# A change to a kernel

A Trainium2 kernel in raw Bass. Each change is traced through the code before it is run; then its result is given, and at the end why.

## The inputs

From the reference program:

~~~python
D_MODEL = 1024
BATCH = 1
SEQ = 512
DEPTH = 2
GRID_W = 64
CTX_LEN = 256
MIX_WIDTH = D_MODEL
F_GROUPS = 4
F_CH = MIX_WIDTH // 2 // F_GROUPS
F_WIDTH = F_GROUPS * F_CH
H_DIFF = 4
DH = MIX_WIDTH // 2 // H_DIFF // 2
DV = 2 * DH
QK_WIDTH = H_DIFF * 2 * DH
ATT_WIDTH = H_DIFF * DV
F0 = 0
Q0 = F0 + F_WIDTH
K0 = Q0 + QK_WIDTH
V0 = K0 + QK_WIDTH
G0 = V0 + ATT_WIDTH
EVEN_IN = G0 + MIX_WIDTH
CONV_WIDTH = MIX_WIDTH
CONV_K = 3
ODD_IN = 4 * CONV_WIDTH
N_EVEN = (DEPTH + 1) // 2
N_ODD = DEPTH // 2
ROPE_BASE = 10000.0
Q_BLOCK = 128
EPS = 1e-6
ATTN_SCALE = DH ** -0.5
HEAD_DIM = 64
A_HEADS = 8
A_KV = 2
B_HEADS = 8
B_KV = 2
C_HEADS = 16
D_FF = 2816
WINDOW = 128
NA_KH = 8
NA_KW = 16
ROPE_THETA = 10000.0
EVEN_IN_2 = (A_HEADS + 2 * A_KV + B_HEADS + 2 * B_KV) * HEAD_DIM
EVEN_OUT = (A_HEADS + B_HEADS) * HEAD_DIM
ODD_IN_2 = 3 * C_HEADS * HEAD_DIM
ODD_OUT = C_HEADS * HEAD_DIM
NEG_INF = -1e30
_drawn_inputs = setup_inputs
def setup_inputs(seed=0):
    out = dict(first_inputs(seed))
    for name, value in second_inputs(seed + 1).items():
        if name != "x":
            out[name + "_2"] = value
    return out
def setup_inputs(seed=0):
    import zlib
    import numpy as np
    out = dict(_drawn_inputs(seed))
    spreads = {}
    factors = {'even_q_norm': 8.0,
     'even_k_norm': 8.0,
     'even_lambda_q1': 8.0,
     'even_subln': 6.927,
     'mix_norm_2': 2.692,
     'a_q_norm_2': 8.0,
     'a_k_norm_2': 8.0,
     'b_sink_2': 64.0,
     'c_rel_bias_2': 7.107}
    for name, (base, spread) in spreads.items():
        noise = np.random.default_rng([zlib.crc32(name.encode()), seed]).standard_normal(out[name].shape)
        drawn = base * np.exp(spread * noise) if base else spread * noise
        out[name] = __import__('jax').numpy.asarray(drawn.astype(out[name].dtype))
    for name, factor in factors.items():
        out[name] = (out[name] * factor).astype(out[name].dtype)
    return out
~~~

## The kernel

This version passes the check below. Parts that the changes do not touch are left out, as marked.

~~~python
import math
from contextlib import ExitStack
import concourse.bass as bass
from concourse import mybir
import numpy as np
P = 128
F32 = mybir.dt.float32
F32R = mybir.dt.float32r
ALU = mybir.AluOpType
ACT = mybir.ActivationFunctionType
AX = mybir.AxisListType
D = 1024
# ... lines 13 to 19 left out
NA_KW = 16
# ... lines 21 to 41 left out
assert all(n % RAW == 0 for _, n in SEGMENTS)
# ... lines 43 to 51 left out
CALLS = []
# ... lines 53 to 68 left out
NEAR = ((0, DH), (DH, P), (3 * DH, P), (5 * DH, DH))
NEAR_CHUNKS = (slice(0, 4, 3), slice(0, 2), slice(1, 3), slice(2, 4))
NEAR_VALUES = [[(0, 0, 2), (3, 0, 1), (1, 1, 2)], [(2, 2, 4), (1, 2, 3), (3, 3, 4)]]
def blocks(ap, first, step):
    block = ap[:, first:first + P]
# ... lines 74 to 84 left out
def build(nc, wstream, vecs, lams, xt, ctxt, cmat, rope, dft, wmask, nmask, nbias, out):
    with ExitStack() as ctx:
# ... lines 87 to 104 left out
        pb = ctx.enter_context(nc.psum_tensor("pb", [P, 8, 512], F32))
        ident, ones, bones, by_pairs, by_partners = (mat[:, i, :] for i in range(5))
        sq = [nb[:, 0, :], nb[:, 1, :]]
        acc, sd, rstd = nb[:, 2, :], nb[:, 3, :], nb[:, 4, :]
        HALF = TOK // 2
        def area(off, a, b):
            return ar[:, off:off + a * b].rearrange("p (a b) -> p a b", a=a)
        def flat(ap):
            return ap.rearrange("p a b -> p (a b)")
        def vcol(name, i=0):
            return vec[:, VEC[name] + i:VEC[name] + i + 1]
        HA = [area(0, KT, KEYS), area(KT * KEYS, KT, KEYS)]
        DFTN = [[area(14336 + 4096 * m + 2048 * s, 4, HALF) for s in range(2)] for m in range(2)]
        FAB = [[area(22528 + 2048 * b + 1024 * s, 4, 256) for s in range(2)] for b in range(2)]
        FU = [[area(26624 + 1024 * b + 512 * s, 1, TOK)[:, 0, :] for s in range(2)] for b in range(2)]
        DFTC = [area(28672 + 256 * s, 1, 256)[:, 0, :] for s in range(2)]
        KA = [area(14336 + 3072 * s, 4, KEYS) for s in range(2)]
        QA = [area(20480 + 2048 * s, 4, TOK) for s in range(2)]
        VA = [area(24576 + 3072 * s, 6, TOK) for s in range(2)]
        PTA = [[area(3072 * b + 1536 * s, 6, 2 * P) for s in range(2)] for b in range(2)]
        YA = [area(6144 + 4096 * s, KT, TOK) for s in range(2)]
        H = [area(4096 * s, KT, TOK) for s in range(2)]
        A_FFN = [area(8192 + JT * TOK * s, JT, TOK) for s in range(2)]
        YO = [area(8192 + 4096 * s, KT, TOK) for s in range(2)]
        E_Q = [[area(8192 + 6144 * g + 2048 * s, 4, TOK) for s in range(2)] for g in range(2)]
        E_K = [[area(8192 + 6144 * g + 4096 + 512 * s, 1, TOK)[:, 0, :] for s in range(2)] for g in range(2)]
        E_VP = [[ar[:, o:o + 8 * P].rearrange("p (s k c) -> p s k c", s=2, k=4)
                 for o in (8192 + 6144 * g + 5120, 20480 + 1024 * g)] for g in range(2)]
        E_PT = [[area(4096 * b + 2048 * s, 4, TOK) for s in range(2)] for b in range(2)]
        Y2 = [area(22528 + 4096 * s, KT, TOK) for s in range(2)]
        O_V = ar[:, 8192:17408].rearrange("p (z k q c) -> p z k q c", z=18, k=4, q=2)
        O_Y = [[ar[:, 8192 + 1024 * hp + TOK * s:8192 + 1024 * hp + TOK * (s + 1)] for hp in range(KT)] for s in range(2)]
        O_QK = [[[area(2048 * b + 1024 * w + 512 * s, 1, TOK)[:, 0, :] for s in range(2)]
                 for w in range(2)] for b in range(2)]
        O_PT = [[area((4096, 25600)[side] + 2048 * s, 4, TOK) for s in range(2)] for side in range(2)]
        O_H = [area(17408 + 4096 * s, KT, TOK) for s in range(2)]
        O_P = [tb[:, :, :].rearrange("p a b -> p (a b)")[:, 3 * P * i:3 * P * (i + 1)] for i in range(10)]
        def bias_buffer(hp):
            if hp % 2:
                return nb[:, 0:2, :].rearrange("p a b -> p (a b)")[:, 0:6 * P]
            return rt[:, 2:4, :].rearrange("p a b -> p (a b)")[:, 2 * P:8 * P]
        def pbuf(u):
            return tb[:, 3 * (u % 2):3 * (u % 2) + 3, :].rearrange("p a b -> p (a b)")
        fold = tiny[:, 56:64]
        ADA_PAIRS = (0, 0, 2, 1, 1, 1, 1, 1, 1, 1, 1, 1, 1, 1, 1, 1, 1)
        V_ORDER = (3, 4, 2, 5, 0, 1)
        SUMS_AT = (9, 13, 17, 20)
        def sum0(u):
            return tiny[:, 32 + u:33 + u]
# ... lines 154 to 159 stand in the diff
        SINK = 3 * P
        def late(v):
            return 2 if v < 14 else 3
        def pair_late(w):
            return [v for v in (w - 3, w - 2) if 0 <= v < 32 and v + late(v) == w]
        def half_side(w):
            return [s for s in (w - 6, w - 5, w - 4)
                    if 0 <= s < 32 and s + 2 + late(s) + (s > 0 and s % 4 == 0) == w]
        V_BANKS = (2, 2)
        PASSES = ((0, 0), (0, 1), (1, 0))
        HI_FIRST = ((0, 0), (1, 0), (0, 1))
        W = (w_hi, w_lo)
        OWN_HOME = {}
        def weights(part, n, t=0):
            if isinstance(t, int) and t == 0 and n in OWN_HOME:
                return ar[:, OWN_HOME[n] + GW * part:OWN_HOME[n] + GW * (part + 1)]
            return W[part][:, n % SPLIT, :]
        OWN_HOME.update({SPL0["odd2_out"] + 2 + i: 17408 + 2 * GW * i for i in range(4)})
        OUT_BANKS = (0, 1, 4, 5, 0, 1, 2, 3)
        OWN_HOME.update({SPL0["even_out"] + 2 + i: 14336 + 2 * GW * i for i in range(5)})
        OWN_HOME.update({SPL0["odd_in"] + 2 + i: 24576 + 2 * GW * i for i in range(2)})
        OWN_HOME.update({SPL0["gate_in"] + 2 + i: 22528 + 2 * GW * i for i in range(2)})
        ROT_BANKS = (4, 7)
        VA_BANKS = (0, 1, 2, 4, 5, 3)
        GAINS = ("q_g", "k_g", "aq_g", "ak_g")
        def gain_of(name, partner=False):
            c = 64 + GAINS.index(name) + (4 if partner else 0)
            return tiny[:, c:c + 1]
        def axial(ap):
            return ap.rearrange("p (h c x) -> p h x c", c=2, x=32)
        def rotated(c):
            return pb[:, ROT_BANKS[calls_before(c, "rope") % 2], :]
        RING0 = COUNT["ada0"] // RAW
        ADA0 = [b.rearrange("p a b -> p (a b)") for b in (raw[:, 0:2, :], raw[:, 2:4, :], tb[:, 4:8, :], rt[:, :, :])]
        s_ada0 = [sem(f"ada0_loaded{p}") for p in range(4)]
        s_raw = [sem(f"raw_loaded{i}") for i in range(RAW)]
        s_apart = sem("first_output_group_loaded")
        APART = rt[:, 0:2, :].rearrange("p a b -> p (a b)")
        def ring_count(g):
            return 16 * (g // RAW + 1 - RING0) - (16 if g % RAW == 0 and g >= RAW0["even_out"] else 0)
        s_hi, s_half = sem("w_hi_split"), sem("w_hi_half_split")
        s_still = sem("still_zero")
        s_split, s_first = sem("w_split"), sem("w_first_half_split")
        s_group = sem("groups_multiplied")
        s_ada = sem("ada_groups_multiplied")
        s_ev = sem("banks_evacuated")
        s_ld = {n: sem("loaded_" + n) for n in ("vec", "mat", "x", "ctx", "rope", "rope2", "dft", "dftc", "x2", "wmask", "lams",
                                                 "nmask")}
# ... lines 208 to 234 left out
        at = {n: sem("attn_" + n) for n in ("s", "mx", "e", "r", "p0", "p", "t", "hi", "lo", "o", "ob", "osq", "oss",
                                            "oln", "ors", "y", "yhi", "ylo", "dg", "oad", "c")}
        bt = {n: sem("attn2_" + n) for n in ("s", "mx", "e", "sink", "r", "p", "t", "hi", "lo", "o", "yhi", "ylo")}
        ct = {n: sem("attn3_" + n) for n in ("s", "mx", "e", "p", "t", "hi", "lo", "o", "yhi", "y0", "ylo", "qk_hi", "bm", "r")}
# ... lines 239 to 241 left out
        ns = {n: sem(f"norm_{n}") for n in ("sq", "acc", "ss", "ln", "rs", "t", "hi", "lo")}
# ... lines 243 to 255 left out
        def norm0(norm, what):
            def of(k):
                if k == "n6x":
                    return KT if what in ("hi", "lo") else 0
# ... lines 260 to 278 left out
        def _(sp):
# ... lines 280 to 318 left out
        def _(pool):
            pool.memset(still[:, :], 0.0).then_inc(s_still, 1)
            pool.wait_ge(s_still, 1)
            def split(g, n, t=0, guard=True, pairs=False, after=None):
                j = n % RAW
                src, hi, lo = raw[:, j, :], weights(0, n, t), weights(1, n, t)
                if pairs:
                    src = axial(src)
                    hi, lo = (w.rearrange("p (h x c) -> p h x c", x=32, c=2) for w in (hi, lo))
# ... lines 328 to 331 left out
                pool.tensor_scalar(hi, src, 1.0, 1.0, ALU.mult, ALU.mult).then_inc(s_hi, 1)
                pool.wait_ge(s_hi, t * RAW + (n + 1))
                pool.tensor_tensor(lo, src, hi.bitcast(F32), ALU.subtract).then_inc(s_split, 1)
# ... lines 335 to 367 left out
            def sinks(w):
                if w >= 16 + 4:
                    pool.wait_ge(bt["e"], 2 * (w - 4) + 2)
                else:
                    pool.wait_ge(bt["t"], 2 * (w - 4) + 2)
                for side in range(2):
                    h = 4 * side + (w % 16) // 4
                    pool.tensor_tensor(tb[:, P_ROWS[w % 4][side], SINK:SINK + 1], vcol("sink", h), still[:, 1:2],
                                       ALU.add).then_inc(bt["sink"], 1)
            def bias_mask(w):
                hp, j = divmod(w, 4)
                first, step = NEAR[j]
# ... lines 380 to 383 left out
                for side in range(2):
                    pool.tensor_tensor(in_two(O_P[2 * (w % 5) + side][:, 0:2 * P]),
                                       in_two(masks[:, 2 * P * j:2 * P * (j + 1)]),
                                       blocks(bias_buffer(hp), 3 * P * side + first - P * (j - 1), step),
                                       ALU.subtract).then_inc(ct["bm"], 1)
            for seg, groups in SEGMENTS:
# ... lines 390 to 425 left out
                if seg == "even2_out":
                    split(g0, n0)
                    for w in range(32):
# ... lines 429 to 433 left out
                        pool.wait_ge(bt["r"], w + 1)
                        for side in range(2):
                            p = tb[:, P_ROWS[w % 4][side], (0 if w < 16 else SINK - n):(n if w < 16 else SINK)]
                            pool.tensor_scalar(p, p, tiny[:, 40 + 2 * (w % 4) + side:41 + 2 * (w % 4) + side], 1.0,
                                               ALU.mult, ALU.mult).then_inc(bt["p"], 1)
# ... lines 439 to 441 left out
                if seg == "odd2_qk":
# ... lines 443 to 447 left out
                    pool.wait_ge(ns["lo"], norm0("n6", "lo") + KT)
# ... lines 449 to 472 left out
        def _(pe):
# ... lines 474 to 478 left out
            def group(bank, n, rhs, ready=None, t=0, kn=KT, k0=0, first=True, last=True,
                      middle=None):
                arrived(n, t)
                for k in range(kn):
# ... lines 483 to 486 left out
                    for i, (a, b) in enumerate(PASSES):
                        mm = pe.matmul(pb[:, bank, :], weights(a, n, t)[:, k * P:(k + 1) * P], rhs(b, k0 + k),
                                       start=(first and k == 0 and i == 0),
                                       stop=(last and k == kn - 1 and i == 2))
                mm.then_inc(s_group, 1)
            def side_by_side(many, tile_no, n, rhs, norm, halves=False):
# ... lines 493 to 496 left out
                for k in range(KT // 2):
                    h_ready(norm, "hi")(k)
# ... lines 499 to 518 left out
            def sum_squares_late(norm, bank=7):
                pe.wait_ge(ns["acc"], norm0(norm, "acc") + KT - 1)
                pe.matmul(pb[:, bank, :], ones, acc, start=True, stop=False)
                pe.wait_ge(ns["sq"], norm0(norm, "sq") + KT)
                pe.matmul(pb[:, bank, :], ones, sq[(KT - 1) % 2], start=False, stop=True).then_inc(ns["ss"], 1)
            def sum_squares(norm, bank=7, n=TOK):
                pe.wait_ge(ns["acc"], norm0(norm, "acc") + KT)
                pe.matmul(pb[:, bank, 0:n], ones, acc[:, 0:n], start=True, stop=True).then_inc(ns["ss"], 1)
            def h_ready(norm, part="lo"):
# ... lines 528 to 557 left out
            def fold_rows(src, bank):
                for q in range(4):
                    mm = pe.matmul(pb[:, bank, 8 * q:8 * q + 8], src[:, q * P:(q + 1) * P], fold, start=True, stop=True)
# ... lines 561 to 605 left out
            def qk_extra(c):
                _, _, gain, _, roped, n = CALLS[c]
# ... lines 608 to 676 left out
            def scores_a(u):
                h, t = divmod(u, 4)
# ... lines 679 to 681 left out
                for i, (a, b) in enumerate(PASSES):
                    for n0, n1, bank in ((0, TOK, 4), (TOK, KEYS, 5)):
                        for m in range(2):
                            rows = slice(64 * m, 64 * m + 64)
                            mm = pe.matmul(pb[:, bank + 2 * m, 0:n1 - n0], QA[a][rows, h, t * P:(t + 1) * P],
# ... lines 687 to 689 left out
            def turn_a(u):
                pe.wait_ge(at["p"], u + 1)
                for half in range(2):
                    if u == 14 and half == 1:
                        even_out_part(0, 2, 3)
                    if u >= 1:
                        pe.wait_ge(at["lo"], 2 * (u - 1) + half + 1)
# ... lines 697 to 702 left out
            def values_a(p, part):
                h, t0 = p // 2, 2 * (p % 2) * P
                if part == 0:
                    pe.wait_ge(at["lo"], 4 * p + 4)
# ... lines 707 to 714 left out
            def out_sums_a(h):
                pe.wait_ge(at["oad"], h + 1)
                pe.wait_ge(at["lo"], min(8 * h + 15, 32))
# ... lines 718 to 793 left out
            def ffn(name):
# ... lines 795 to 803 left out
                with pe.Fori(0, 2) as t:
                    for m in range(4):
                        bank_free(t0 + 44 + m, t * 4)
                        for c in range(3):
                            pe.wait_ge(ft["alo"], JT * i + min(8 * c + 8, JT))
                            group(m, n0 + 44 + 3 * m + c, lambda b, k: A_FFN[b][:, k, :], None, t * 12,
                                  kn=min(8, JT - 8 * c), k0=8 * c, first=(c == 0), last=(c == 2))
                if FFN_NEXT[name] == "n8":
                    sum_squares_late(FFN_NEXT[name])
            ffn("ffn0")
            def even2_tile(m):
                bank_free(TILE0["even2"] + m)
                def extras():
                    if m == 1:
                        sum_squares("n3", 5)
                    if 1 <= m <= 10:
                        qk_extra(12 + m - 1)
                group(m % 4, SPL0["even2"] + m, lambda b, k: H[b][:, k, :], h_ready("n3") if m == 0 else None,
                      middle=extras)
            for m in range(11):
                even2_tile(m)
            def turn_v(i):
                pe.wait_ge(s_ev, TILE0["even2"] + 11 + i)
                if i == 1:
                    pe.wait_ge(s_vlo, 4)
                for t in range(4):
                    mm = pe.transpose(pb[:, V_BANKS[i], t * P:(t + 1) * P], tb[:, 6 + i, t * P:(t + 1) * P], ident)
                mm.then_inc(s_vt, 1)
            def pair_b(w):
                return w // 16, (w % 16) // 4, w % 4
            def scores_b(w):
                g, i, j = pair_b(w)
                if 2 <= w < 18:
                    pe.wait_ge(bt["e"], 2 * (w - 2) + 2)
                elif w >= 18:
                    pe.wait_ge(bt["mx"], w - 1)
                lo, hi = (0, 4) if g == 0 else (chunks_of(j)[0], chunks_of(j)[-1] + 1)
                for q, (a, b) in enumerate(PASSES):
                    for side in range(2):
                        rows = slice(64 * side, 64 * side + 64)
                        mm = pe.matmul(pb[:, S_BANKS[w % 2][side], 0:(hi - lo) * P],
                                       E_Q[g][a][rows, i, j * P:(j + 1) * P], E_K[g][b][rows, lo * P:hi * P],
                                       start=(q == 0), stop=(q == 2))
                        if q == 2:
                            mm.then_inc(bt["s"], 1)
            def turn_b(w):
                g, i, j = pair_b(w)
                for side in range(2):
# ... lines 852 to 862 stand in the diff
            BANDED = [[(1, 0, 2), (0, 0, 2), (2, 1, 2)], [(2, 2, 4), (3, 2, 4), (1, 2, 3)]]
            def values_b(half, side):
                head = half // 2
                g = head // 4
                pe.wait_ge(bt["lo"], 4 * half + 2 + side + 1)
                if side == 0 and half % 2 == 0 and head >= 1:
                    pe.wait_ge(bt["ylo"], head)
                pieces = (BANDED if g else GLOBAL)[half % 2]
                for c, (k, q0, q1) in enumerate(pieces):
                    for q, (a, b) in enumerate(PASSES):
                        mm = pe.matmul(pb[:, 2, q0 * P:q1 * P], E_VP[g][a][:, side, k, :],
                                       E_PT[side][b][:, k, q0 * P:q1 * P],
                                       start=(side == 0 and c == 0 and q == 0),
                                       stop=(side == 1 and c == len(pieces) - 1 and q == 2))
                if side == 1:
                    mm.then_inc(bt["o"], 1)
            pe.wait_ge(s_ev, TILE0["even2"] + 10)
            pe.wait_ge(s_qlo, 17)
            def out_piece(m, k0, k1):
                arrived(SPL0["even2_out"] + m)
                for k in range(k0, k1):
                    pe.wait_ge(bt["ylo"], k + 1)
                    for i, (a, b) in enumerate(PASSES):
                        mm = pe.matmul(pb[:, m, :], weights(a, SPL0["even2_out"] + m)[:, k * P:(k + 1) * P],
                                       Y2[b][:, k, :], start=(k == 0 and i == 0), stop=(k == KT - 1 and i == 2))
                if k1 == KT:
                    mm.then_inc(s_group, 1)
            for w in range(32 + 5):
                if w == 1:
                    pe.wait_ge(s_qm, 21)
                if w == 2:
                    pe.wait_ge(s_qm, 22)
                if w == 16:
                    pe.wait_ge(s_qlo, 22)
                if w < 32:
                    scores_b(w)
                if w == 0:
                    turn_v(0)
                if w == 1:
                    even2_tile(11)
                if w == 2:
                    turn_v(1)
                for v in pair_late(w):
                    turn_b(v)
                if w == 4:
                    pe.wait_ge(s_vlo, 6)
                for s in half_side(w):
                    values_b(s // 2, s % 2)
                if w == 34:
                    pe.wait_ge(bt["mx"], 31)
# ... lines 913 to 921 left out
            for half in range(2):
# ... lines 923 to 926 left out
                for i in range(4):
                    n = SPL0["odd2_v"] + 4 * half + i
                    arrived(n)
                    for kk in range(2):
                        k = 2 * i + kk
                        if half == 0:
                            pe.wait_ge(ns["lo"], norm0("n6x", "lo") + k + 1)
# ... lines 934 to 946 left out
            def scores_c(w):
                hp, j = divmod(w, 4)
# ... lines 949 to 951 left out
                first, step = NEAR[j]
                qq, kk = O_QK[hp % 2]
                for i, (a, b) in enumerate(PASSES):
                    for side in range(2):
                        rows = slice(64 * side, 64 * side + 64)
                        mm = pe.matmul(in_two(pb[:, C_BANKS[side], 0:2 * P]), qq[a][rows, j * P:(j + 1) * P],
                                       blocks(kk[b][rows, :], first, step), start=(i == 0), stop=(i == 2))
                        if i == 2:
                            mm.then_inc(ct["s"], 1)
            def turn_c(w):
                for side in range(2):
                    n = 2 * w + side
                    pe.wait_ge(ct["p"], n + 1)
                    if n >= 3:
                        pe.wait_ge(ct["lo"], n - 2)
# ... lines 967 to 971 left out
            def values_c(half, side):
                hp, which = divmod(half, 2)
                pe.wait_ge(ct["lo"], 4 * half + 2 + side + 1)
# ... lines 975 to 984 left out
            def qk_piece(n):
                m, piece = divmod(n, 4)
                if piece == 0:
                    pe.wait_ge(s_ev, TILE0["odd2_qk"] + (m - 1 if m > 1 else -4))
                    arrived(SPL0["odd2_qk"] + m)
                    if m == 0:
                        pe.wait_ge(ns["lo"], norm0("n6", "lo") + KT)
# ... lines 992 to 1037 left out
        def _(act):
# ... lines 1039 to 1045 left out
            def norm_rstd(norm, bank=7, n=TOK, dst=rstd):
# ... lines 1047 to 1049 left out
                act.activation(sd[:, 0:n], pb[:, bank, 0:n], ACT.Ln, scale=1.0 / D, bias=eps_col)\
                    .then_inc(ns["ln"], 1)
                act.wait_ge(ns["ln"], norm0(norm, "ln") + 1)
                act.activation(dst[:, 0:n], sd[:, 0:n], ACT.Exp, scale=-0.5).then_inc(ns["rs"], 1)
            def norm_hi(norm, k, dst, t_in, shift=None):
                act.wait_ge(ns["t"], norm0(norm, "t") + k + 1)
                if shift is None:
                    act.activation(dst, t_in, ACT.Copy).then_inc(ns["hi"], 1)
                else:
                    act.activation(dst, t_in, ACT.Identity, bias=shift).then_inc(ns["hi"], 1)
# ... lines 1060 to 1081 left out
            for k in range(KT):
                scale, shift = par[:, 16 + k:17 + k], par[:, 32 + k:33 + k]
                if k % 2:
                    if k >= 2:
                        act.wait_ge(ns["lo"], k - 1)
                    act.activation(pb[:, 3, :], x[:, k, :], ACT.Identity, scale=scale, bias=shift).then_inc(s_odd, 1)
                act.activation(HA[0][:, k, 0:TOK], x[:, k, :], ACT.Identity, scale=scale, bias=shift)\
                    .then_inc(ns["hi"], 1)
# ... lines 1090 to 1100 left out
            act.wait_ge(ns["lo"], norm0("n0c", "lo") + 8)
# ... lines 1102 to 1127 left out
            def qk_square(c, bank):
                n = CALLS[c][5]
                act.activation(sq[n != TOK][:, 0:n], pb[:, bank, 0:n], ACT.Square).then_inc(s_qsq, 1)
            def qk_rotate(c, bank):
                out = rotated(c)
                for i in range(4):
                    to, of = 32 * i, 32 * (i ^ 1)
                    ins = act.activation(out[to:to + 32, :], pb[of:of + 32, bank, :], ACT.Copy,
# ... lines 1136 to 1148 left out
            def qk_hi_part(c, dst):
                act.wait_ge(s_qm, c + 1)
                act.activation(dst, tb[:, 4, 0:CALLS[c][5]], ACT.Copy).then_inc(s_qhi, 1)
# ... lines 1152 to 1180 left out
            def turned_hi(v, half):
                act.wait_ge(at["t"], 2 * v + half + 1)
                act.activation(PTA[v // 2 % 2][0][:, 3 * half:3 * half + 3, (v % 2) * P:(v % 2) * P + P],
                               pb[:, 2 + half, 0:3 * P].rearrange("p (a b) -> p a b", a=3),
                               ACT.Copy).then_inc(at["hi"], 1)
# ... lines 1186 to 1231 left out
            def next_norm(norm, m, evacuated):
                act.wait_ge(s_ev, evacuated)
                if norm == "n6":
                    gain = vcol("mix_g", 8 + m)
                    act.activation(inner(H[0][:, m, :]), inner_columns(x[:, m, :]), ACT.Copy, scale=gain)
                    act.activation(edges(H[0][:, m, :]), edge_columns(x[:, m, :]), ACT.Copy, scale=gain)\
                        .then_inc(ns["hi"], 1)
                if norm in LATER:
# ... lines 1240 to 1242 left out
                    act.activation(tile(H[0], m), xtile(m), ACT.Copy, scale=scale).then_inc(ns["hi"], 1)
            def tail(norm, tile0):
# ... lines 1245 to 1247 left out
                if norm == "n1":
                    norm_rstd(norm, 3, dst=pb[:, 4, :])
                elif norm != "n3":
                    norm_rstd(norm)
            def hi_tiles(norm, shift=None, permute=False):
                for k in range(KT):
                    act.wait_ge(ns["t"], norm0(norm, "t") + k + 1)
                    dst, src = H[0][:, k, :], pb[:, 5 + k % 2, :] if norm == "n1" else tb[:, k % 2, :]
                    if permute:
                        dst, src = col_order(O_H[0][:, k, :]), by_column(src)
                    if permute and k == 6:
                        v_rows_hi(0)
                    if shift is None:
                        act.activation(dst, src, ACT.Copy).then_inc(ns["hi"], 1)
                    else:
                        act.activation(dst, src, ACT.Identity, bias=par[:, shift + k:shift + k + 1])\
                            .then_inc(ns["hi"], 1)
# ... lines 1265 to 1277 left out
                        act.wait_ge(s_ev, t * 4 + (t0 + 2 * j + 1))
                        act.activation(tb[:, 2 + j, :], tb[:, j, :], ACT.Silu).then_inc(ft["s"], 1)
                        act.wait_ge(ft["a"], t * 2 + (JT * i + j + 1))
                        act.activation(tile(A_FFN[0], t * 2 + j), tb[:, 6 + j, :], ACT.Copy)\
                            .then_inc(ft["ahi"], 1)
                act.preload_act_table_set(LN_EXP)
                tail(nxt, t0 + 44)
            ffn("ffn0")
            dest = {0: E_Q[0][0][:, 0, :], 1: E_Q[0][0][:, 1, :], 2: E_Q[0][0][:, 2, :], 3: E_Q[0][0][:, 3, :],
                    4: E_K[0][0], 5: E_K[1][0], 6: E_Q[1][0][:, 0, :], 7: E_Q[1][0][:, 1, :],
                    8: E_Q[1][0][:, 2, :], 9: E_Q[1][0][:, 3, :]}
            c = 12
            for m in range(10):
                act.wait_ge(s_group, SPL0["even2"] + m + 1)
                if CALLS[c][2] is not None:
                    qk_square(c, m % 4)
                qk_rotate(c, m % 4)
                if m > 0:
                    qk_hi_part(c - 1, dest[m - 1])
                if CALLS[c][2] is not None:
                    qk_root(c)
                if m == 0:
                    act.wait_ge(s_eps, 1)
                    act.wait_ge(s_qrs, 2 * calls_before(c, "norm") + 2)
                    norm_rstd("n3", 5, dst=acc)
                c += 1
            qk_hi_part(21, dest[9])
            wm = nb[:, 1, 0:3 * P]
            act.dma_start(wm, wmask).then_inc(s_ld["wmask"], 16)
            def v_hi(i):
                act.wait_ge(s_vt, i + 1)
                act.wait_ge(s_zero, 2 * (i + 1))
                for side in range(2):
                    cols = slice(64 * side, 64 * side + 64)
                    act.activation(E_VP[i][0][:, side, :, cols],
                                   pb[:, V_BANKS[i], :].rearrange("p (k c) -> p k c", k=4)[:, :, cols], ACT.Copy)\
                        .then_inc(s_vhi, 1)
            for w in range(32 + 6):
                for s in half_side(w - 1):
                    if s % 4 == 3:
                        head = s // 4
                        act.wait_ge(bt["o"], 2 * head + 2)
                        act.activation(Y2[0][:, head, :], pb[:, 2, :], ACT.Copy).then_inc(bt["yhi"], 1)
                for v in pair_late(w):
                    j = v % 4
                    c0, cs = (0, 4) if v < 16 else (chunks_of(j)[0], len(chunks_of(j)))
                    if v % 2 == 0 and v >= 4:
# ... lines 1325 to 1333 stand in the diff
                    n = TOK if g == 0 else P * len(chunks_of(j))
                    act.wait_ge(bt["mx"], w + 1)
                    if w == 3:
                        act.wait_ge(s_vt, 2)
                    if g == 1:
                        act.wait_ge(bt["sink"], 2 * (w - 16) + 2)
                    elif w >= 4:
                        act.wait_ge(bt["t"], 2 * (w - 4) + 2)
                    for side in range(2):
                        p, col = tb[:, P_ROWS[w % 4][side], (0 if g == 0 else SINK - n):(n if g == 0 else SINK + 1)], \
                            2 * (w % 4) + side
                        act.activation(p, pb[:, S_BANKS[w % 2][side], 0:n] if g == 0 else p, ACT.Exp,
                                       bias=tiny[:, 8 + col:9 + col], accum_out=tiny[:, 16 + col:17 + col])\
                            .then_inc(bt["e"], 1)
                if w in (0, 2):
                    v_hi(w // 2)
            tail("n4", TILE0["even2_out"])
            act.dma_start(rt[:, 0:3, :].rearrange("p a b -> p (a b)")[:, 0:8 * P], nmask)\
                .then_inc(s_ld["nmask"], 16)
            ffn("ffn1")
            ffn("ffn2")
            def v_rows_hi(half):
                act.wait_ge(s_group, SPL0["odd2_v"] + 4 * half + 4)
                for t in range(4):
                    act.activation(O_V[:, 8 * half + 2:8 * half + 10, t, 0, :],
                                   pb[:, 4 * half + t, :].rearrange("p (z c) -> p z c", z=8), ACT.Copy,
                                   scale=rcol[:, t:t + 1]).then_inc(s_vhi, 1)
            act.wait_ge(s_csum, 1)
            act.activation(tiny[:, 48:52], pb[:, 6, 0:4], ACT.Ln, scale=1.0 / D, bias=eps_col).then_inc(s_rcol, 1)
            act.wait_ge(s_rcol, 1)
            act.activation(rcol, tiny[:, 48:52], ACT.Exp, scale=-0.5).then_inc(s_rcol, 1)
            act.wait_ge(s_rcol, 2)
            hi_tiles("n6", permute=True)
            v_rows_hi(1)
            def load_bias(hp):
                act.dma_start(bias_buffer(hp).rearrange("p (h c) -> p h c", h=2),
                              nbias[2 * hp:2 * hp + 2].rearrange("h p c -> p h c")).then_inc(s_nb[hp % 2], 16)
            def qk_hi(m):
                i, w = divmod(m, 2)
                if i >= 2:
                    act.wait_ge(ct["s"], 8 * (i - 1))
                act.wait_ge(s_group, SPL0["odd2_qk"] + m + 1)
                act.activation(O_QK[i % 2][w][0], pb[:, m % 2, :], ACT.Copy, scale=-SCALE if w == 0 else 1.0)\
                    .then_inc(ct["qk_hi"], 1)
            load_bias(0)
            load_bias(1)
            qk_hi(0)
            qk_hi(1)
            for w in range(32 + 5):
                if w % 2 == 1 and (w + 3) // 2 < 16:
                    qk_hi((w + 3) // 2)
                if w >= 6 and w % 2 == 0:
                    half = (w - 6) // 2
                    hp, which = divmod(half, 2)
# ... lines 1388 to 1398 left out
                if 2 <= w < 34:
# ... lines 1400 to 1403 left out
                    for side in range(2):
                        n = 2 * v + side
                        act.wait_ge(ct["t"], n + 1)
                        act.activation(O_PT[side][0][:, NEAR_CHUNKS[j], j * P:(j + 1) * P],
                                       in_two(pb[:, CT_BANKS[n % 3], 0:2 * P]),
                                       ACT.Copy).then_inc(ct["hi"], 1)
                if w < 32:
                    hp, j = divmod(w, 4)
# ... lines 1412 to 1425 left out
        def _(dve):
# ... lines 1427 to 1468 left out
            def norm_now(norm, k, src, rs, scale, t_buf):
                if k >= 2:
                    dve.wait_ge(ns["lo"], norm0(norm, "lo") + k - 1)
                dve.scalar_tensor_tensor(t_buf, src, scale, rs, ALU.mult, ALU.mult).then_inc(ns["t"], 1)
            def norm_lo(norm, k, dst_lo, dst_hi, t_buf, shift=None):
                dve.wait_ge(ns["hi"], norm0(norm, "hi") + k + 1)
                if shift is None:
                    dve.wait_ge(ns["t"], norm0(norm, "t") + k + 1)
                    dve.tensor_tensor(dst_lo, t_buf, dst_hi, ALU.subtract).then_inc(ns["lo"], 1)
                else:
                    dve.wait_ge(ns["t"], norm0(norm, "t") + k + 1)
                    dve.scalar_tensor_tensor(dst_lo, t_buf, shift, dst_hi, ALU.add, ALU.subtract)\
                        .then_inc(ns["lo"], 1)
            dve.wait_ge(s_xr, KT)
            def n0_even(k):
                if k >= 2:
                    dve.wait_ge(ns["lo"], k - 1)
                dve.tensor_scalar(pb[:, 2, :], x[:, k, :], par[:, 16 + k:17 + k], par[:, 32 + k:33 + k],
                                  ALU.mult, ALU.add).then_inc(s_even, 1)
            def n0_lo(k):
                dve.wait_ge(s_odd if k % 2 else s_even, k // 2 + 1)
                dve.wait_ge(ns["hi"], k + 1)
                dve.tensor_tensor(HA[1][:, k, 0:TOK], pb[:, 2 + k % 2, :], HA[0][:, k, 0:TOK].bitcast(F32),
                                  ALU.subtract).then_inc(ns["lo"], 1)
# ... lines 1493 to 1524 left out
            for m in range(6):
# ... lines 1526 to 1531 left out
                if 1 <= m < 5:
                    g = m - 1
                    for half in range(2):
                        dve.wait_ge(s_fab_hi, 2 * g + half + 1)
                        dst = [FAB[g % 2][s][:, 2 * half:2 * half + 2, :].rearrange("p a b -> p (a b)")
                               for s in range(2)]
                        dve.tensor_tensor(dst[1], pb[:, 4 + half, :], dst[0].bitcast(F32), ALU.subtract)\
# ... lines 1539 to 1547 left out
            def qk_gain(c, bank):
                _, _, gain, scale, roped, n = CALLS[c]
# ... lines 1550 to 1553 left out
                if not roped:
                    dve.wait_ge(s_qsq, calls_before(c, "norm") + 1)
                    dve.tensor_scalar(tb[:, 5, 0:n], pb[:, bank, 0:n], scale, None, ALU.mult).then_inc(s_qcx, 1)
# ... lines 1557 to 1560 left out
                dve.scalar_tensor_tensor(tb[:, 1, :], pb[:, bank, :], scale, rt[:, 0 if gain is not None else 2, :],
# ... lines 1562 to 1573 left out
            def qk_done(c, evacuated):
                _, _, gain, scale, roped, n = CALLS[c]
# ... lines 1576 to 1594 left out
            def qk_lo_part(c, hi, lo):
                dve.wait_ge(s_qhi, c + 1)
                dve.tensor_tensor(lo, tb[:, 4, 0:CALLS[c][5]], hi.bitcast(F32), ALU.subtract).then_inc(s_qlo, 1)
# ... lines 1598 to 1613 left out
            def v_part_lo(n):
                t = V_ORDER[n]
                bank = VA_BANKS[t]
                dve.wait_ge(s_vhi, n + 1)
                dve.tensor_tensor(VA[1][:, t, :], pb[:, bank, :], VA[0][:, t, :].bitcast(F32), ALU.subtract)\
                    .then_inc(s_ev if bank < 4 else s_vlo, 1)
# ... lines 1620 to 1629 left out
            def turned_lo(v, half):
                cols = slice((v % 2) * P, (v % 2) * P + P)
                dst = [PTA[v // 2 % 2][part][:, 3 * half:3 * half + 3, cols] for part in range(2)]
                dve.wait_ge(at["hi"], 2 * v + half + 1)
                dve.tensor_tensor(dst[1], pb[:, 2 + half, 0:3 * P].rearrange("p (a b) -> p a b", a=3),
                                  dst[0].bitcast(F32), ALU.subtract).then_inc(at["lo"], 1)
# ... lines 1636 to 1699 left out
            def update(norm, m, bank, scale, permute=False):
                xm, src = xtile(m), pb[:, bank, :]
# ... lines 1702 to 1704 left out
            def tail(norm, seg, groups_per_tile, group0, tile0, scale, permute=False, bank0=0, banks=None):
# ... lines 1706 to 1710 left out
                for m in range(8):
# ... lines 1712 to 1715 left out
                    if norm == "n6":
                        dve.wait_ge(ns["hi"], norm0("n6x", "hi") + m + 1)
                        dve.wait_ge(s_ev, tile0 + m + 1)
                        hi, gain = H[0][:, m, :].bitcast(F32), vcol("mix_g", 8 + m)
                        dve.scalar_tensor_tensor(inner(H[1][:, m, :]), inner_columns(x[:, m, :]), gain, inner(hi),
                                                 ALU.mult, ALU.subtract)
                        for side in range(2):
                            ins = dve.scalar_tensor_tensor(edges(H[1][:, m, :])[:, side], edge_columns(x[:, m, :])[:, side],
                                                           gain, edges(hi)[:, side], ALU.mult, ALU.subtract)
                        ins.then_inc(ns["lo"], 1)
                    if norm in LATER:
                        gain, i = LATER[norm]
                        dve.wait_ge(ns["hi"], norm0(norm, "hi") + m + 1)
                        dve.wait_ge(s_ev, tile0 + m + 1)
                        dve.scalar_tensor_tensor(H[1][:, m, :], x[:, m, :], vcol(gain, i + m),
                                                 H[0][:, m, :].bitcast(F32), ALU.mult, ALU.subtract)\
                            .then_inc(ns["lo"], 1)
# ... lines 1733 to 1742 left out
            def norm_tiles(norm, scale, shift=None, permute=False):
                dve.wait_ge(ns["rs"], norm0(norm, "rs") + 1)
                root, t_buf = (pb[:, 4, :], pb[:, 5:7, :]) if norm == "n1" else (rstd, tb[:, 0:2, :])
                for k in range(KT + 1):
                    if k < KT:
                        norm_now(norm, k, x[:, k, :], root, scale(k), t_buf[:, k % 2, :])
                    if k >= 1:
                        q = k - 1
                        lo, hi, t_in = H[1][:, q, :], H[0][:, q, :].bitcast(F32), t_buf[:, q % 2, :]
                        if permute:
                            lo, hi, t_in = col_order(O_H[1][:, q, :]), col_order(O_H[0][:, q, :].bitcast(F32)), \
# ... lines 1754 to 1756 left out
                        norm_lo(norm, q, lo, hi, t_in, None if shift is None else shift(q))
# ... lines 1758 to 1841 left out
            wm = nb[:, 1, 0:3 * P]
            minus_sink = tiny[:, 48:56].rearrange("p (s i) -> p s i", s=2)
            def reciprocals(v):
                c = 2 * (v % 4)
                dve.wait_ge(bt["e"], 2 * v + 2)
                dve.reciprocal(tiny[:, 40 + c:42 + c], tiny[:, 16 + c:18 + c]).then_inc(bt["r"], 1)
            for w in range(32 + 6):
                if 1 <= w < 17 and w != 2:
                    reciprocals(w - 1)
                if w < 32:
                    g, i, j, c = w // 16, (w % 16) // 4, w % 4, 2 * (w % 4)
                    dve.wait_ge(bt["s"], 2 * w + 2)
                    s0, s1 = S_BANKS[w % 2]
                    if g == 0:
                        dve.tensor_reduce(tiny[:, 8 + c:10 + c], pb[:, s0:s1 + 1, :], AX.X, ALU.max, negate=True)\
                            .then_inc(bt["mx"], 1)
                    else:
                        cs = chunks_of(j)
                        n, first = P * len(cs), (cs[0] - j + 1) * P
                        if w == 16:
                            dve.wait_ge(s_ld["wmask"], 16)
                        dve.wait_ge(bt["t"], 2 * (w - 4) + 2)
                        b = 32 + 2 * (w % 2)
                        for side in range(2):
                            link(dve.tensor_tensor_reduce(tb[:, P_ROWS[w % 4][side], SINK - n:SINK],
                                                          pb[:, S_BANKS[w % 2][side], 0:n], wm[:, first:first + n],
                                                          1.0, -3.0e38, ALU.add, ALU.max,
                                                          tiny[:, b + side:b + side + 1]))
                        dve.scalar_tensor_tensor(tiny[:, 8 + c:10 + c], tiny[:, b:b + 2], -1.0, minus_sink[:, :, i],
                                                 ALU.mult, ALU.min).then_inc(bt["mx"], 1)
                if 17 <= w < 33:
                    reciprocals(w - 1)
                if w == 1:
                    v_lo(0)
                    reciprocals(1)
                    v_copy(1)
                if w == 3:
                    v_lo(1)
                for s in half_side(w - 1):
                    if s % 4 == 3:
                        head = s // 4
                        dve.wait_ge(bt["yhi"], head + 1)
                        dve.tensor_tensor(Y2[1][:, head, :], pb[:, 2, :], Y2[0][:, head, :].bitcast(F32),
                                          ALU.subtract).then_inc(bt["ylo"], 1)
                for v in pair_late(w):
                    j = v % 4
                    c0, cs = (0, 4) if v < 16 else (chunks_of(j)[0], len(chunks_of(j)))
# ... lines 1889 to 1896 stand in the diff
            ffn("ffn2")
            def v_rows_lo(half):
                for t in range(4):
                    dve.wait_ge(s_vhi, 10 + 4 * half + t + 1)
                    dst = [O_V[:, 8 * half + 2:8 * half + 10, t, s, :] for s in range(2)]
                    dve.scalar_tensor_tensor(dst[1], pb[:, 4 * half + t, :].rearrange("p (z c) -> p z c", z=8),
                                             rcol[:, t:t + 1], dst[0].bitcast(F32), ALU.mult, ALU.subtract)\
                        .then_inc(s_ev, 1)
            norm_tiles("n6", lambda k: vcol("mix_g", 8 + k), permute=True)
            v_rows_lo(1)
            def qk_lo(m):
                i, w = divmod(m, 2)
                dve.wait_ge(ct["qk_hi"], m + 1)
                dve.scalar_tensor_tensor(O_QK[i % 2][w][1], pb[:, m % 2, :], -SCALE if w == 0 else 1.0,
                                         O_QK[i % 2][w][0].bitcast(F32), ALU.mult, ALU.subtract)\
                    .then_inc(s_ev, 1)
            qk_lo(0)
            qk_lo(1)
            for w in range(32 + 5):
                if w % 2 == 1 and (w + 3) // 2 < 16:
                    qk_lo((w + 3) // 2)
                if w >= 6 and w % 2 == 0:
                    half = (w - 6) // 2
                    hp, which = divmod(half, 2)
                    dve.wait_ge(ct["yhi"], 2 * half + 2)
                    cols = slice(2 * P * which, 2 * P * (which + 1))
                    for side in range(2):
                        rows = slice(64 * side, 64 * side + 64)
                        dve.tensor_tensor(nb[rows, 2, 0:2 * P], pb[0:64, 7, 2 * P * side:2 * P * (side + 1)],
                                          O_Y[0][hp][rows, cols].bitcast(F32), ALU.subtract).then_inc(ct["y0"], 1)
                    for side in range(2):
                        rows = slice(64 * side, 64 * side + 64)
                        dve.wait_ge(ct["y0"], 2 * half + side + 1)
                        dve.tensor_tensor(O_Y[1][hp][rows, cols], pb[64:128, 7, 2 * P * side:2 * P * (side + 1)],
                                          nb[rows, 2, 0:2 * P], ALU.add).then_inc(ct["ylo"], 1)
                if w < 32:
                    j, c = w % 4, 2 * (w % 4)
                    n = 2 * P
                    dve.wait_ge(ct["s"], 2 * w + 2)
                    dve.wait_ge(ct["bm"], 2 * w + 2)
                    for side in range(2):
                        p = O_P[2 * (w % 5) + side][:, 0:n]
                        dve.tensor_tensor_reduce(p, pb[:, C_BANKS[side], 0:n], p, 1.0, 3.0e38, ALU.add, ALU.min,
                                                 tiny[:, 8 + c + side:9 + c + side]).then_inc(ct["mx"], 1)
                if 2 <= w < 34:
                    v = w - 2
                    j = v % 4
                    for side in range(2):
                        dst = [O_PT[side][part][:, NEAR_CHUNKS[j], j * P:(j + 1) * P] for part in range(2)]
                        n = 2 * v + side
                        dve.wait_ge(ct["hi"], n + 1)
                        dve.tensor_tensor(dst[1], in_two(pb[:, CT_BANKS[n % 3], 0:2 * P]),
                                          dst[0].bitcast(F32), ALU.subtract).then_inc(ct["lo"], 1)
# ... lines 1950 to 1960 left out
def constants():
# ... lines 1962 to 1991 left out
    for j, (first, step) in enumerate(NEAR):
        for b in range(2):
            token = first + step * b + k
# ... lines 1995 to 1999 left out
def kernel(**inputs):
# ... lines 2001 to 2041 left out
    wstream = np.concatenate([parts[name] for name, _ in SEGMENTS])
# ... lines 2043 to 2059 left out
    for cc in range(NA_KW):
        for r in range(ROWS):
            first = 32 + (NA_KW - 1) - NA_KW - cc
            nb_[:, cc, r] = rel[:, ROWS - 1 - r:2 * ROWS - 1 - r, first:first + 3 * NA_KW].transpose(0, 2, 1)
# ... lines 2064 to 2077 left out
~~~

## The check

Each version is built for the chip and then run in the instruction-level simulator with its race detector on. The run must end, and the outputs must be finite and agree with the reference within bounds. A version can fail by a data race, a semaphore race, a deadlock, NaN or inf, wrong values, a read of memory that it has not written, or a refusal by the build. The simulator fills memory that was never written with NaN and refuses most reads of bytes that still belong to an earlier tile. The race detector takes semaphore waits and drains, with what follows from them, as order. Queue order serves between TensorE's matmuls and transposes, except in the row-tile case below; on another engine it does not order a compute instruction's write after an earlier compute instruction's read, whatever the distance. It also counts as data races, when nothing orders them, two engines on one PSUM bank and 32-partition quadrant, reads included; two matmuls from different row tiles of one tiling mode into one bank and quadrant; and two Pool instructions in which different Q7 cores both read or both write the same 16 partitions, the cores being counted from each operand's start partition. A wait on an engine's compute instruction covers its earlier compute instructions. Most reads of SBUF or PSUM bytes last written under another tensor's name are refused, padding included.

## Change 1, to the kernel above

~~~diff
--- before.py
+++ after.py
@@ -154,6 +154,21 @@
         C_WIN = tb[:, 3, 0:KT * 38].rearrange("p (k c) -> p k c", k=KT)
         S_BANKS = ((0, 1), (4, 5))
         T_BANKS = (3, 6, 7)
+        def turned(n):
+            w, side = divmod(n, 2)
+            if w < 16:
+                return T_BANKS[n % 3], 0, n - 3
+            a, b, c = T_BANKS[2], T_BANKS[0], T_BANKS[1]
+            if w % 4 == 0:
+                return a, 2 * P * side, max(2 * w - 4, 29)
+            if w % 4 == 1:
+                return (c, 0, 2 * w - 3) if side else (b, 0, max(2 * w - 5, 30))
+            if w % 4 == 2:
+                return (b, 0, 2 * w - 2) if side else (a, 0, 2 * w - 3)
+            return c, 2 * P * side, 2 * w - 3
+        def turn_place_b(n, width):
+            bank, first, _ = turned(n)
+            return pb[:, bank, first:first + width]
         C_BANKS = (4, 5)
         CT_BANKS = (2, 3, 6)
         P_ROWS = ((5, 3), (0, 1), (2, 4), (6, 7))
@@ -852,11 +867,11 @@
                     n = 2 * w + side
                     pe.wait_ge(bt["p"], n + 1)
                     if n >= 3:
-                        pe.wait_ge(bt["lo"], n - 2)
+                        pe.wait_ge(bt["lo"], turned(n)[2] + 1)
                     cs = 4 if g == 0 else len(chunks_of(j))
                     off = 0 if g == 0 else SINK - cs * P
                     for c in range(cs):
-                        mm = pe.transpose(pb[:, T_BANKS[n % 3], c * P:(c + 1) * P],
+                        mm = pe.transpose(turn_place_b(n, cs * P)[:, c * P:(c + 1) * P],
                                           tb[:, P_ROWS[w % 4][side], off + c * P:off + (c + 1) * P], ident)
                     mm.then_inc(bt["t"], 1)
             GLOBAL = [[(k, 2 * half, 2 * half + 2) for k in range(4)] for half in range(2)]
@@ -1325,9 +1340,9 @@
                         act.wait_ge(bt["o"], v // 2 - 1)
                     for side in range(2):
                         n = 2 * v + side
-                        act.wait_ge(bt["t"], n + 1)
+                        act.wait_ge(bt["t"], 2 * v + 2 if v >= 16 and j in (0, 3) else n + 1)
                         act.activation(E_PT[side][0][:, c0:c0 + cs, j * P:(j + 1) * P],
-                                       pb[:, T_BANKS[n % 3], 0:cs * P].rearrange("p (a b) -> p a b", a=cs),
+                                       turn_place_b(n, cs * P).rearrange("p (a b) -> p a b", a=cs),
                                        ACT.Copy).then_inc(bt["hi"], 1)
                 if w < 32:
                     g, j = w // 16, w % 4
@@ -1889,8 +1904,8 @@
                     for side in range(2):
                         n = 2 * v + side
                         dst = [E_PT[side][part][:, c0:c0 + cs, j * P:(j + 1) * P] for part in range(2)]
-                        dve.wait_ge(bt["hi"], n + 1)
-                        dve.tensor_tensor(dst[1], pb[:, T_BANKS[n % 3], 0:cs * P].rearrange("p (a b) -> p a b", a=cs),
+                        dve.wait_ge(bt["hi"], 2 * v + 2 if v >= 16 and j in (0, 3) else n + 1)
+                        dve.tensor_tensor(dst[1], turn_place_b(n, cs * P).rearrange("p (a b) -> p a b", a=cs),
                                           dst[0].bitcast(F32), ALU.subtract).then_inc(bt["lo"], 1)
             tail("n4", "even2_out", 1, SPL0["even2_out"], TILE0["even2_out"], lambda m: 1.0)
             ffn("ffn1")
~~~

### Trace

1. The diff, hunk by hunk.
 - Hunk 1 adds `turned(n)`, giving bank, first column and index of the last `lo` to await, and `turn_place_b`. It touches PSUM banks 3, 6, 7.
 - Hunk 2 (PE, `turn_b`): the `bt["lo"]` wait becomes `turned(n)[2] + 1`, and the transposes write to `turn_place_b`.
 - Hunk 3 (ACT): the `bt["t"]` wait becomes `2 * v + 2` where v >= 16 and j is 0 or 3; the read moves to `turn_place_b`.
 - Hunk 4 (DVE): the same for the `bt["hi"]` wait and the read.

2. Placement, with a=7, b=3, c=6. For w < 16 the function returns `T_BANKS[n % 3], 0, n - 3`, so the wait is n-2 as before and nothing changes. For w >= 16:
 - w%4==0: bank 7, columns 0 and 256
 - w%4==1: side 0 bank 3, side 1 bank 6
 - w%4==2: side 0 bank 7, side 1 bank 3
 - w%4==3: bank 6, columns 0 and 256

 Does each fit a bank? The body of `chunks_of` is left out. `BANDED` uses chunk 0 for blocks 0-1, 1 for 0-2, 2 for 1-3 and 3 for 2-3, which gives 2, 3, 3, 2 chunks for j=0..3, and SINK = 3*P agrees. Widths are 256, 384, 384, 256. Two of 256 fill 512 fp32 columns exactly, and 384 fits alone.

3. Does each PE write wait for the last reader of its bank? `lo` rises by one per n in order, so n is finished at n+1.
 - w=16, bank 7: the earlier users have n%3==2, the last being n=29 (30 is on bank 3, 31 on bank 6). max(28, 29)=29, so the wait is 30. Covered.
 - w=17 side 0, bank 3: last n=30; max(29, 30)=30, wait 31. Side 1, bank 6: last n=31; 2*17-3=31, wait 32. Covered.
 - w=18 side 0, bank 7: last are n=32, 33; 33, wait 34. Side 1, bank 3: last n=34; 2*18-2=34, wait 35. Covered.
 - w=19, bank 6: last n=35; 35, wait 36 for both sides. Covered.
 - w=20, bank 7: last n=36 (w=18 side 0); max(36, 29)=36. Covered.
 - w=21 side 0, bank 3: last n=37; max(37, 30)=37. Side 1, bank 6: last are n=38, 39; 39. Covered.
 - w=31, bank 6: last n=59 (w=29 side 1); 2*31-3=59. Covered.

 Since `lo` n follows `hi` n on DVE, the wait also covers the ACT read. All the period-4 cases repeat the same arithmetic.

4. Shared bank, PE against ACT. At v=16 both sides write bank 7; could ACT read side 0 while PE transposes side 1? ACT waits `2 * v + 2`=34, that is both final transposes, before its first read. j=3 on bank 6 has the same wait. For j=1 and j=2 the two sides lie in different banks, so n+1 is enough. For j=2, side 1 goes to bank 3 while ACT reads bank 7: no conflict.

5. Shared bank, ACT against DVE. PSUM reads by two engines on one bank and quadrant collide, as the Trainium skill's PSUM page states. At v=16, DVE waits hi >= 34, so both ACT reads are finished before DVE touches bank 7. The reverse: which later ACT read uses bank 7? v=18 side 0, after t >= 37, whose transposes waited lo >= 34, so DVE has left. For v=17, DVE reads bank 3 after hi >= 35 while ACT may be on bank 6. For v=18 side 1, ACT reads bank 3 after the transpose that waited lo >= 35. For v=19, ACT's bank 6 reads follow lo >= 36. Closed in both directions.

6. Does a transpose in a shared bank harm the other half? PE writes issue in order, and the skill's PSUM page says `first_mm` clears bits, not data. No accumulation group of `values_b` shares these banks (it uses bank 2), and scores use 0, 1, 4, 5. Data in columns 0:256 stays.

7. Deadlock. Old waits were n-2; new ones are:
 - w=16: 30, 30 (old 30, 31)
 - w=17: 31, 32 (old 32, 33)
 - w=18: 34, 35 (old 34, 35)
 - w=19: 36, 36 (old 36, 37)
 - w=20: 37, 37 (old 38, 39)

 None is stronger than before. The stronger ACT wait needs side 1's transpose, which for j=0 and 3 waits only on `lo` of earlier pairs and on `bt["p"]` n+1. Pool scales both sides in a row after `bt["r"]` w+1. The stronger DVE wait needs hi of side 1, which ACT issues next, with no wait on `lo` of side 0. In iterations: v=18 is turned at w=21, and `lo` of v=17 comes at DVE trip 20, which needs t >= 34 (PE trip 19) for its reduction. No cycle.

8. Did the weaker `lo` waits carry anything else? `values_b` waits on `lo` itself: half 8 waits 35 and 36, covering v=16 and 17. The `tb` rows are rewritten by DVE only after `bt["t"]` `2 * (w - 4) + 2`. `E_PT` is guarded by the `bt["o"]` wait, `v // 2 - 1`; v=20 needs 9, so half 8 (columns 0 and 1) is done. `scores_b` is guarded by `bt["mx"]` for w >= 18. None leans on the changed wait.

9. Who takes banks 3, 6, 7 next? Bank 6 now ends at n=62, 63 instead of 61; bank 7 at 60 instead of 62; bank 3 at 61 instead of 63. The last `values_b` (s=31, trip 36) waits lo >= 64 on PE, so PE writes after the loop follow every read. Trip 34's `bt["mx"]` 31 frees banks 0 and 1 (w=30); the lines after it are left out, so which pieces run there is not shown. Bank 3's release comes earlier than before, so a wait made for the old n=63 would still suffice. `even2_tile(11)` on bank 3 belongs to w=1, among unchanged trips.

10. Operands. `turn_place_b(n, cs * P)[:, c * P:(c + 1) * P]` is a slice of a slice of `pb`, fp32 at aligned starts (column 256 is byte 1024). The rearrange with a=cs divides evenly. PE, ACT and DVE all take the same place for the same n, so the bytes read are the bytes just transposed, under the same tensor.

11. Weighing: no fault found. The riskiest access is ACT's and DVE's reading of two halves of one bank for j=0 and 3; it closes with `2 * v + 2` on both waits, and the reuse indices match the last occupant in every case. The residue is only the left-out lines 913-921. A pass is expected.

Verdict before the run: it passes the check (chance of passing: 93 in 100).

### Result

The version passed the check. It also gave the right result on a Trainium2 chip.

## Why change 1 passed

A near version failed with a data race:

~~~text
PsumBankConflict: PSUM bank conflict (core 0): DVE READ(pb) and the earlier Activation READ(pb) both use PSUM bank 7, partitions 0-31, and nothing orders them: the earlier instruction is Activation instruction #507 and engine DVE is only synchronized with Activation instructions through #506.
Prior Instruction I-10767 : ACT Activation wait:S[attn2_t]>=34 out=[dt.float32r@ar_set+4096:[[30720, 128], [512, 2], [1, 128]]] in=[dt.float32@pb_set+3840:[[4096, 128], [1, 256]], 0, 1, 0] func=ActivationFunctionType.Copy  update:S[attn2_hi]++1
[cut]
~~~

From that version to this one:

~~~diff
--- before.py
+++ after.py
@@ -1905,5 +1905,5 @@
                         n = 2 * v + side
                         dst = [E_PT[side][part][:, c0:c0 + cs, j * P:(j + 1) * P] for part in range(2)]
-                        dve.wait_ge(bt["hi"], n + 1)
+                        dve.wait_ge(bt["hi"], 2 * v + 2 if v >= 16 and j in (0, 3) else n + 1)
                         dve.tensor_tensor(dst[1], turn_place_b(n, cs * P).rearrange("p (a b) -> p a b", a=cs),
                                           dst[0].bitcast(F32), ALU.subtract).then_inc(bt["lo"], 1)
~~~

From w=16 on, `turned` puts both sides of j=0 (bank 7) and of j=3 (bank 6) into one bank, at columns `2 * P * side`. The easiest break is two engines in that bank at once. The rule comes from the message and agrees with the PSUM page: two engines on one bank and quadrant collide, reads included, even at disjoint columns.

Two waits keep it right. ACT's `2 * v + 2` holds its first read until PE has written both halves. DVE's `2 * v + 2` on `bt["hi"]` holds its first read until both ACT reads are done.

The near version differs only in the DVE wait, left at `n + 1`. At v=16, side 0, that is 33, ACT's read of n=32, the #506 of the message. ACT instruction #507 (`wait:S[attn2_t]>=34`, input at 3840 = 7*512+256) is side 1's read in bank 7, n=33, still unordered against DVE. With 34, DVE waits for it. In the kernel before, n=32 used bank 7 and n=33 bank 3, so `n + 1` was enough.

Reuse holds because `turned(n)[2] + 1` covers each bank's last occupant, for example 37 for w=20 after n=36.

The trace in hindsight. The forecast was right. Step 5 decided it: "DVE waits hi >= 34, so both ACT reads are finished before DVE touches bank 7". The near run confirms that this wait is needed. The reuse indices of step 3, the wait table of step 7 and the last occupants of step 9 (n=60, 61 and 62, 63) recount correctly. Step 2 inferred the widths 256, 384, 384, 256 because the body of `chunks_of` is left out, and step 9 could not see lines 913 to 921. The pass settles both doubts for the simulator, and the correct result on the chip agrees.

To carry over. When a change packs two tiles handled by different engines into one PSUM bank, check that each engine's first access waits for the previous engine's last access to the whole bank, reads included, not merely to its own half.
